# A change to a kernel

A Trainium2 kernel in Tile. Each change is traced through the code before it is run; then its result is given, and at the end why.

## The inputs

From the reference program:

~~~python
D_MODEL = 1024
BATCH = 1
SEQ = 512
DEPTH = 2
HEAD_DIM = 64
N_Q_HEADS = 8
N_KV_HEADS = 2
GQA_GROUP = N_Q_HEADS // N_KV_HEADS
WINDOW = 128
ROPE_THETA = 10000.0
RET_HEADS = 4
RET_QK_DIM = 128
RET_V_DIM = 2 * RET_QK_DIM
RET_CHUNK = 128
RET_THETA = 10000.0
D_FF = 4 * D_MODEL
EPS = 1e-6
ATT_Q = N_Q_HEADS * HEAD_DIM
ATT_KV = N_KV_HEADS * HEAD_DIM
RET_QK = RET_HEADS * RET_QK_DIM
RET_V = RET_HEADS * RET_V_DIM
SPLIT_SIZES = (ATT_Q, ATT_KV, ATT_KV, RET_QK, RET_QK, RET_V, RET_V, D_MODEL, D_MODEL)
W_IN = sum(SPLIT_SIZES)
SPLIT_POINTS = tuple(int(v) for v in np.cumsum(SPLIT_SIZES)[:-1])
kernel_name = "hybrid_swa_sink_retention_gated"
_drawn_inputs = setup_inputs
def setup_inputs(seed: int = 0) -> dict:
    key = jax.random.key(seed)
    ks = jax.random.split(key, 12)
    f32 = jnp.float32
    def nrm(k, shape, fan_in):
        return jax.random.normal(k, shape, f32) * (fan_in ** -0.5)
    return {
        "x": jax.random.normal(ks[0], (BATCH, SEQ, D_MODEL), f32),
        "g_mix": 1.0 + 0.05 * jax.random.normal(ks[1], (DEPTH, D_MODEL), f32),
        "w_in": nrm(ks[2], (DEPTH, D_MODEL, W_IN), D_MODEL),
        "sinks": 0.5 * jax.random.normal(ks[3], (DEPTH, N_Q_HEADS), f32),
        "w_a": nrm(ks[4], (DEPTH, ATT_Q, D_MODEL), ATT_Q),
        "w_b": nrm(ks[5], (DEPTH, RET_V, D_MODEL), RET_V),
        "w_out": nrm(ks[6], (DEPTH, D_MODEL, D_MODEL), D_MODEL),
        "g_mlp": 1.0 + 0.05 * jax.random.normal(ks[7], (DEPTH, D_MODEL), f32),
        "w_up": nrm(ks[8], (DEPTH, D_MODEL, D_FF), D_MODEL),
        "w_down": nrm(ks[9], (DEPTH, D_FF, D_MODEL), D_FF),
        "g_final": 1.0 + 0.05 * jax.random.normal(ks[10], (D_MODEL,), f32),
    }
def setup_inputs(seed=0):
    import zlib
    import numpy as np
    out = dict(_drawn_inputs(seed))
    spreads = {}
    factors = {'sinks': 7.584}
    for name, (base, spread) in spreads.items():
        noise = np.random.default_rng([zlib.crc32(name.encode()), seed]).standard_normal(out[name].shape)
        drawn = base * np.exp(spread * noise) if base else spread * noise
        out[name] = __import__('jax').numpy.asarray(drawn.astype(out[name].dtype))
    for name, factor in factors.items():
        out[name] = (out[name] * factor).astype(out[name].dtype)
    return out
~~~

## The kernel

This version passes the check below. Parts that the changes do not touch are left out, as marked.

~~~python
from contextlib import ExitStack
from functools import partial
import numpy as np
import concourse.bass as bass
import concourse.tile as tile
from concourse import mybir
from concourse._compat import with_exitstack
from concourse.masks import make_identity
F32 = mybir.dt.float32
F32R = mybir.dt.float32r
AF = mybir.ActivationFunctionType
ALU = mybir.AluOpType
AX = mybir.AxisListType
PSUM = bass.MemoryType.PSUM
P = 128
T = 512
D = 1024
KD = D // P
DEPTH = 2
NB = T // P
HEAD_DIM = 64
N_Q = 8
N_KV = 2
RET_HEADS = 4
RET_QK = 128
RET_V = 256
D_FF = 4096
EPS = 1e-6
MASKED = -3.0e38
O_Q = 0
O_K = O_Q + N_Q * HEAD_DIM
O_V = O_K + N_KV * HEAD_DIM
O_RQ = O_V + N_KV * HEAD_DIM
O_RK = O_RQ + RET_HEADS * RET_QK
O_RV = O_RK + RET_HEADS * RET_QK
O_RG = O_RV + RET_HEADS * RET_V
O_GA = O_RG + RET_HEADS * RET_V
O_GB = O_GA + D
N_IN = 46
UNIT = 1024
WARM = 10
PACE = 0.8
DEEP = 3
DELAY = 2
ASIDE = 48
FIRST_WIDE, LAST_WIDE = 6, 32
BETWEEN = (0, 2, 4, 5)
PARKED = ((("w_b", 0), ("w_b", 2), ("w_out", 6), ("w_up", 4), ("w_up", 6), ), (("w_b", 0), ("w_b", 2), ("w_out", 6), ("w_up", 4), ("w_up", 6), ))
PAIR_US, PLAIN_US = 2.45, 5.45
THREE = ()
BY_DMA = (
# ... lines 52 to 58 left out
H = T // 2
CROSSED = (0, 1, 4, 5, 2, 3, 6, 7)
def paired_rows(layer):
    return 6 if layer in THREE else 4
def unit_order(layer):
    def plain(name, *at):
        return [(name, i) for i in range(*at)]
    def pairs(src, *firsts):
        return [("pair", j, part, src) for j in firsts for part in range(4)]
# ... lines 68 to 82 left out
def mlp_sequence():
    seq = [("first", 0, 0), ("pair", 0, 2), ("pair", 0, 3)]
    for q in range(3):
        for i in range(4):
            seq += [("down", q, i), ("pair", q + 1, i)]
    return seq + [("last", 3, 0)]
def wide(chunk):
    return FIRST_WIDE <= chunk < LAST_WIDE
class Slots:
    def __init__(self, tiles):
        self.free = [[(t, i) for i in range(4)] for t in tiles]
    def one(self):
        part = [f for f in self.free if 0 < len(f) < 4]
        f = min(part, key=len) if part else next(f for f in self.free if f)
        return f.pop(0)
    def four(self):
        i = next(i for i, f in enumerate(self.free) if len(f) == 4)
        got, self.free[i] = self.free[i], []
        return got[0][0], got
    def give(self, *slots):
        for s in slots:
            own = [f for f in self.free if f and f[0][0] is s[0]]
            if own:
                own[0].append(s)
            else:
                next(f for f in self.free if not f).append(s)
def view(slot):
    return slot[0][:, slot[1], :]
@with_exitstack
def decoder(ctx, tc, xT, x_first, w_in, w_a, w_b, w_out, w_up, w_down, tables, decay, band, triangles, g_last, out):
    nc = tc.nc
    weights = {"w_in": w_in, "w_a": w_a, "w_b": w_b, "w_out": w_out, "w_up": w_up, "w_down": w_down}
    const = ctx.enter_context(tc.tile_pool(name="const", bufs=1))
    wpool = ctx.enter_context(tc.tile_pool(name="wpool", bufs=3))
    tmp = ctx.enter_context(tc.tile_pool(name="tmp", bufs=6))
    small = ctx.enter_context(tc.tile_pool(name="small", bufs=6))
    dram = ctx.enter_context(tc.tile_pool(name="dram", bufs=1, space=bass.MemoryType.DRAM))
    ps_mm = ctx.enter_context(tc.tile_pool(name="ps_mm", bufs=5, space=PSUM))
    ps_aux = ctx.enter_context(tc.tile_pool(name="ps_aux", bufs=3, space=PSUM))
    def f32(ap):
        return ap.bitcast(F32)
    def temp(name="t"):
        return tmp.tile([P, T], F32, tag="t", name=name)
    def big(name, dtype=F32):
        return tmp.tile([P, 2, T], dtype, tag="big", name=name, bufs=7)
    def bank(pool, name):
        return pool.tile([P, T], F32, tag=pool.name, name=name)
    n_gain, n_sink = 2 * DEPTH * KD, DEPTH * N_Q
    little_x = const.tile([P, P + KD * T], F32, name="x")
# ... lines 132 to 136 left out
    slots = Slots([const.tile([P, 4, T], F32R, name=f"r{i}") for i in range(14)])
    spill, aside = (dram.tile([P, KD, T], F32, name=n) for n in ("spill", "aside"))
    order = [(layer, *u) for layer in range(DEPTH) for u in unit_order(layer)]
    raws, parts, homes = {}, {}, []
    state = {"next": 0, "loaded": 0, "split": 0}
    def halves(i):
        return (slice(0, UNIT // 2), slice(UNIT // 2, UNIT)) if i < 3 else (slice(0, UNIT),)
    last_low = []
    def raw_tile():
        return wpool.tile([P, UNIT], F32, tag="raw", name="raw")
    x_next = [1]
    def load_x():
        k = x_next[0]
        x_next[0] += 1
        nc.sync.dma_start(x[:, k, :], xT[:, k, :])
    def load_until(n):
        while state["loaded"] < min(n, len(order)):
# ... lines 154 to 157 left out
            else:
                raws[i] = raw_tile()
                for at in halves(i):
                    queue = nc.scalar if i == 0 and at.start == 0 else nc.sync
                    load = queue.dma_start(raws[i][:, at], weights[name][layer, j][:, at]).ins
                    if queue is nc.sync:
# ... lines 164 to 166 left out
            state["loaded"] += 1
            if by_dma and by_dma[0][0] <= starts[i]:
                with tc.issue_after(last_load[0]):
                    add_up(*by_dma.pop(0)[1:])
    LEFT, RIGHT = slice(0, UNIT // 2), slice(UNIT // 2, UNIT)
    made = [(layer, *at) for layer, own in enumerate(PARKED) for at in own] + [(layer, *at) for _, layer, at in BY_DMA]
    park = {at: dram.tile([P, 4, T], F32, name="sums_%d_%s_%d" % at) for at in made}
    def is_parked(i):
        return order[i][1] == "pair" and (order[i][0], order[i][4], order[i][2]) in park
    starts, last_load = [0.0], []
    for u in order:
        starts.append(starts[-1] + (PAIR_US if u[1] == "pair" else PLAIN_US))
    by_dma = list(BY_DMA)
    def add_up(layer, at):
        src, j = at
        one, two = (weights[src][layer, j + a] for a in range(2))
        s = [park[layer, src, j][:, n, :] for n in range(4)]
        nc.sync.dma_start(s[0], two[:, RIGHT])
        nc.sync.dma_start(s[2], two[:, RIGHT])
        nc.gpsimd.dma_start(s[0], two[:, LEFT], accum_op=ALU.add)
        nc.gpsimd.dma_start(s[2], one[:, LEFT], accum_op=ALU.add)
        nc.gpsimd.dma_start(s[1], s[0])
        nc.gpsimd.dma_start(s[1], one[:, LEFT], accum_op=ALU.add)
        nc.gpsimd.dma_start(s[3], s[1])
        nc.gpsimd.dma_start(s[3], one[:, RIGHT], accum_op=ALU.add)
    def load_part(i):
        layer, _, j, part, src = order[i]
        one, two = (weights[src][layer, j + a] for a in range(2))
        if is_parked(i):
            sums = park[layer, src, j]
            raws[i] = raw_tile()
            sides = ((one[:, LEFT], sums[:, 0, :]), (sums[:, 1, :], one[:, RIGHT]), (sums[:, 2, :], sums[:, 3, :]), (two[:, LEFT],))
            for side, part_of in zip((LEFT, RIGHT), sides[part]):
                last_load[:] = [nc.sync.dma_start(raws[i][:, side], part_of).ins]
            return
# ... lines 202 to 206 left out
        elif part == 1:
            raws[i] = big("raw2").rearrange("p a t -> p (a t)")
            nc.sync.dma_start(raws[i][:, RIGHT], one[:, RIGHT])
    def raws_ahead(layer, src, j):
        two = [big("ahead").rearrange("p a t -> p (a t)") for _ in range(2)]
        for b, w in enumerate(two):
            nc.sync.dma_start(w, weights[src][layer, j + b])
        return two
    def sums_ahead(at, two):
        w1, w2 = two
        s1 = temp("ahead1")
        nc.vector.tensor_tensor(s1, w2[:, RIGHT], w2[:, LEFT], ALU.add)
        nc.vector.tensor_tensor(w2[:, RIGHT], w1[:, LEFT], w2[:, RIGHT], ALU.add)
        nc.vector.tensor_tensor(w1[:, LEFT], s1, w1[:, LEFT], ALU.add)
        nc.vector.tensor_tensor(w1[:, RIGHT], w1[:, RIGHT], w1[:, LEFT], ALU.add)
        for n, part in enumerate((s1, w1[:, LEFT], w2[:, RIGHT], w1[:, RIGHT])):
            nc.sync.dma_start(park[at][:, n, :], part)
    def add_part(i):
# ... lines 225 to 231 left out
        elif part == 2:
            raws[i] = big("raw3").rearrange("p a t -> p (a t)")
            w1, w2, z2 = raws[i - 2], raws[i + 1], raws[i - 1]
            nc.vector.tensor_tensor(raws[i][:, LEFT], w1[:, LEFT], w2[:, RIGHT], ALU.add)
            nc.vector.tensor_tensor(raws[i][:, RIGHT], z2[:, RIGHT], z2[:, LEFT], ALU.add)
    def split_until(n):
        while state["split"] < min(n, len(order)):
            i = state["split"]
            load_until(i + 3)
            paired = order[i][1] == "pair"
            if paired and not is_parked(i):
                add_part(i)
            raw = raws[i]
            if homes and i >= len(order) - len(homes):
                home = homes[len(order) - 1 - i]
                hi, lo = (home[:, 2 * a : 2 * a + 2, :].rearrange("p a t -> p (a t)") for a in range(2))
            else:
                first = (ASIDE, ASIDE) if paired else (0, 0)
                if paired and order[i][4] == "w_up" and wide(order[i][2]):
                    first = (ASIDE, 0)
                hi, lo = (
                    wpool.tile([P, UNIT + P], F32R, tag=n, name=n)[:, a : a + UNIT] for n, a in zip(("hi", "lo"), first)
                )
            for at in (LEFT,) if paired and order[i][3] == 3 else halves(i):
                if i == 0 and at.start == 0:
                    nc.vector.tensor_copy(hi[:, at], raw[:, at])
                else:
                    nc.scalar.activation(hi[:, at], raw[:, at], AF.Copy)
                last_low[:] = [nc.vector.tensor_tensor(lo[:, at], raw[:, at], f32(hi[:, at]), ALU.subtract).ins]
            raws.pop(i - 3 if paired and not is_parked(i) else i, None)
            parts[i] = (hi, lo)
            state["split"] += 1
    def unit(name, layer):
        i = state["next"]
        assert order[i][:2] == (layer, name), (order[i], layer, name)
        state["next"] += 1
        split_until(i + 3)
        return parts.pop(i)
# ... lines 270 to 272 left out
    ones = const.tile([P, P], F32R, name="ones")
# ... lines 274 to 277 left out
    for _ in range(WARM):
        nc.tensor.matmul(warm.rearrange("p (a b) -> p a b", b=P), ones, ones.unsqueeze(1).broadcast_to([P, 4, P]), start=True, stop=True)
    mask = const.tile([P, 2 * P], F32, name="mask")
    nc.sync.dma_start(mask, band)
    nc.sync.dma_start(keep, triangles)
    ident = const.tile([P, P], F32, name="ident")
# ... lines 284 to 289 left out
    def products(ps, pairs, start, stop, resume=False):
        n = len(pairs)
        for i, ((ah, al), (bh, bl)) in enumerate(pairs):
            more = {"skip_group_check": True} if resume else {}
            nc.tensor.matmul(ps, ah, bh, start=start and i == 0, stop=False, **more)
            nc.tensor.matmul(ps, ah, bl, start=False, stop=False, **more)
            nc.tensor.matmul(ps, al, bh, start=False, stop=stop and i == n - 1, **more)
    def split(hi, lo, src, scale=None):
        if scale is None:
            nc.scalar.activation(hi, src, AF.Copy)
            nc.vector.tensor_tensor(lo, src, f32(hi), ALU.subtract)
        else:
            nc.scalar.activation(hi, src, AF.Copy, scale=scale)
            nc.vector.scalar_tensor_tensor(lo, src, scale, f32(hi), ALU.mult, ALU.subtract)
    xs, x_homes = [], []
    def new_input():
        x_homes[:] = [slots.four() for _ in range(KD // 2)]
        xs[:] = [(x_homes[k // 2][0][:, k % 2, :], x_homes[k // 2][0][:, 2 + k % 2, :]) for k in range(KD)]
    def old_input():
        for t in x_homes:
            slots.give(*t[1])
    background = []
    credit = [0.0]
    def advance(rate=1.0):
        credit[0] += rate
        while credit[0] >= 1.0:
            credit[0] -= 1.0
            while background:
                try:
                    next(background[0])
                    break
                except StopIteration:
                    background.pop(0)
    def drain():
        while background:
            advance()
    def chunk(name, layer, moving, evacuate, rate=1.0):
        hi, lo = unit(name, layer)
        n = len(moving)
        ps = bank(ps_mm, "mm")
        pairs = [((hi[:, k * P : (k + 1) * P], lo[:, k * P : (k + 1) * P]), moving[k]) for k in range(n)]
        advance(rate)
        products(ps, pairs[: n // 2], True, False)
        advance(rate)
        products(ps, pairs[n // 2 :], False, True)
        evacuate(ps)
    def group(name, layer, moving, evacuates, meanwhile=None):
        banks = [bank(ps_mm, "mm") for _ in range(4)]
        for u in range(4):
            hi, lo = unit(name, layer)
            for j in range(2):
                k = 2 * u + j
                for c, ps in enumerate(banks):
                    cols = slice(j * T + c * P, j * T + (c + 1) * P)
                    products(ps, [((hi[:, cols], lo[:, cols]), moving[k])], k == 0, k == KD - 1)
            if meanwhile and u in meanwhile:
                meanwhile[u]()
        return [partial(evacuate, ps) for ps, evacuate in zip(banks, evacuates)]
    def all_of(steps):
        for step in steps:
            step()
    def two_chunks(name, layer, moving, evacuates):
        banks = [bank(ps_mm, "mm") for _ in range(2)]
        for u in range(2):
            hi, lo = unit(name, layer)
            for j in range(4):
                k = 4 * u + j
                for c, ps in enumerate(banks):
                    cols = slice((2 * j + c) * P, (2 * j + c + 1) * P)
                    products(ps, [((hi[:, cols], lo[:, cols]), moving[k])], k == 0, k == KD - 1)
        for ps, evacuate in zip(banks, evacuates):
            evacuate(ps)
    def square_sum(acc, src, first):
        if first:
            nc.scalar.activation(acc, src, AF.Square)
        else:
            sq = temp("sq")
            nc.scalar.activation(sq, src, AF.Square)
            nc.vector.tensor_tensor(acc, acc, sq, ALU.add)
    def sum_parts(acc, folded=True):
        sh = tmp.tile([P, T], F32R, tag="sh", name="sh", bufs=1)
        if folded:
            upper, lower = slice(0, P // 2), slice(P // 2, P)
            rest = temp("rest")[upper, :]
            nc.scalar.activation(rest, acc[lower, :], AF.Copy)
            nc.vector.tensor_tensor(rest, rest, acc[upper, :], ALU.add)
            split(sh[upper, :], sh[lower, :], rest)
            return [sh]
        sl = tmp.tile([P, T], F32R, tag="sl", name="sl", bufs=1)
        split(sh, sl, acc)
        return [sh, sl]
    def inverse_rms_apart(both, n, dest):
        ps = bank(ps_aux, "ssq")
        for i, part in enumerate(both):
            nc.tensor.matmul(ps, ones, part, start=i == 0, stop=i == len(both) - 1)
        own = temp("own")[:, :P]
        for b in range(NB):
            rows, cols = slice(32 * b, 32 * b + 32), slice(b * P, (b + 1) * P)
            nc.scalar.activation(own[rows, :], ps[rows, cols], AF.Sqrt, bias=eps[rows, :], scale=1.0 / n)
        nc.vector.reciprocal(own, own)
        row = dram.tile([NB, P], F32, tag="row", name="row", bufs=2)
        nc.sync.dma_start(row, own[0 : P : P // NB, :])
        nc.sync.dma_start(dest, row.rearrange("b t -> (b t)").unsqueeze(0).broadcast_to([P, T]))
    def inverse_rms_halved(both, n, dest):
        ps = bank(ps_aux, "ssq")
        for i, part in enumerate(both):
            nc.tensor.matmul(ps, ones, part, start=i == 0, stop=i == len(both) - 1)
        own = temp("own")[:, : T // 2]
        sides = [(slice(a * P // 2, (a + 1) * P // 2), slice(a * T // 2, (a + 1) * T // 2)) for a in range(2)]
        for rows, cols in sides:
            nc.scalar.activation(own[rows, :], ps[rows, cols], AF.Sqrt, bias=eps[rows, :], scale=1.0 / n)
        nc.vector.reciprocal(own, own)
        for rows, cols in sides:
            for there, _ in sides:
                nc.scalar.activation(dest[there, cols], own[rows, :], AF.Copy)
    def inverse_rms(both, n, dest):
        ps = bank(ps_aux, "ssq")
        for i, part in enumerate(both):
            nc.tensor.matmul(ps, ones, part, start=i == 0, stop=i == len(both) - 1)
        nc.scalar.activation(dest, ps, AF.Sqrt, bias=eps, scale=1.0 / n)
        nc.vector.reciprocal(dest, dest)
    acc_of = {}
    def scaled_input(k, which):
        split(*xs[k], x[:, k, :], gain[:, which * KD + k : which * KD + k + 1])
    def squared_input(k, which):
        if k == 0:
            acc_of[which] = tmp.tile([P, T], F32, tag="acc", name="acc", bufs=1)
        square_sum(acc_of[which], x[:, k, :], k == 0)
    class Rms:
        def __init__(self, which, folded):
            self.which, self.folded = which, folded
        def prepare(self):
            self.parts = sum_parts(acc_of.pop(self.which), self.folded)
        def finish(self):
            self.value = tmp.tile([P, T], F32, tag="rstd", name="rstd", bufs=2)
            (inverse_rms if self.folded else inverse_rms_halved)(self.parts, D, self.value)
    def end(layer, uT):
        homes.extend(slots.four()[0] for _ in range(4))
        gains = [temp("gains") for _ in range(2)]
        for f in range(2):
            nc.sync.dma_start(gains[f], g_last[:, f * T : (f + 1) * T])
        two = [big("x0") for _ in range(2)]
        x0 = [two[b // 2][:, b % 2, :] for b in range(NB)]
        sums = [small.tile([P, 8], F32, tag="st", name="st") for _ in range(NB)]
        def turned(f, b, at=slice(0, T)):
            pt = bank(ps_aux, "xT")[:, : at.stop - at.start]
            for i, c in enumerate(range(at.start // P, at.stop // P)):
                nc.tensor.transpose(pt[:, i * P : (i + 1) * P], x[:, 4 * f + c, b * P : (b + 1) * P], ident)
            return pt
        def multiply(ps, k, b, weights, start, stop, resume=False, at=slice(0, T)):
            hi, lo = weights
            cols, rows = slice((k % 2) * T + at.start, (k % 2) * T + at.stop), slice(b * P, (b + 1) * P)
            products(ps, [(tuple(m[:, rows] for m in uT[k]), (hi[:, cols], lo[:, cols]))], start, stop, resume)
# ... lines 443 to 445 left out
        for u in range(4):
            weights = unit("w_down", layer)
            split_until(state["next"] + 2 + u)
            for j in range(2):
                k = 2 * u + j
                for b, ps in enumerate(banks):
                    multiply(ps, k, b, weights, k == 0, k == KD - 1)
        H = T // 2
        steps = [(b, at) for b in range(NB) for at in ((slice(0, T),) if b < NB - 1 else (slice(0, H), slice(H, T)))]
        def seeded(b, at):
            ps = bank(ps_mm, "mm")[:, : at.stop - at.start]
            nc.scalar.activation(ps, turned(1, b, at), AF.Copy)
            return ps
# ... lines 459 to 466 left out
        for i, (b, at) in enumerate(steps):
# ... lines 468 to 490 left out
    def layer_body(layer):
        g_mix, g_mlp = 2 * layer, 2 * layer + 1
        rms_mix, rms_mlp = Rms(g_mix, True), Rms(g_mlp, False)
        def rstd():
            return rms_mix.value
        def forms_home():
            t = slots.four()
            form = t[0].rearrange("p a (b t) -> p (a b) t", t=H).rearrange("p (j k s) t -> p j k s t", k=2, s=2)
            return t, form
        def sum_input(by_form, b, ks):
            (b11, b12), (b21, b22) = ((t[:, :, :H], t[:, :, H:]) for t in b)
            f = [big("sums").rearrange("p a (b t) -> p (a b) t", t=H) for _ in range(2)]
            t1, t2, t3, t4 = f[0][:, 0:2, :], f[0][:, 2:4, :], f[1][:, 0:2, :], f[1][:, 2:4, :]
            def parts_of_forms(j):
                t = by_form[2 * (j // 2) + ks // 2]
                return [t[:, :, :, s, :] for s in range(2)]
            nc.vector.tensor_tensor(t1, b12, b11, ALU.subtract)
            nc.vector.tensor_tensor(t2, b22, t1, ALU.subtract)
            split(*parts_of_forms(0), f[0].rearrange("p (j k) t -> p j k t", k=2), -1.0)
            nc.vector.tensor_tensor(t3, b22, b12, ALU.subtract)
            nc.vector.tensor_tensor(t4, t2, b21, ALU.subtract)
            split(*parts_of_forms(2), f[1].rearrange("p (j k) t -> p j k t", k=2))
        def scaled_pair(ks, which):
            b = [big("xg") for _ in range(2)]
            for part, g in ((0, ks), (1, ks + 4)):
                for i in range(2):
                    col = which * KD + g + i
                    nc.scalar.activation(b[part][:, i, :], x[:, g + i, :], AF.Copy, scale=gain[:, col : col + 1])
            return b
        def form_of(by_form):
            return lambda j: [by_form[2 * (j // 2) + k // 2][:, j % 2, k % 2, :, :] for k in range(4)]
        def block(half, tokens):
            at = slice(tokens * H, tokens * H + H)
            return [x_homes[k // 2][0][:, k % 2 :: 2, at] for k in range(4 * half, 4 * half + 4)]
        FIRST, SECOND = slice(0, H), slice(H, T)
        def narrow_pair(pool, step, form, block, put):
            def multiply(ps, weights, left, moving, start=True):
                hi, lo = weights
                cols = [slice((0 if left else 4 * P) + k * P, (0 if left else 4 * P) + (k + 1) * P) for k in range(4)]
                pairs = [((hi[:, c], lo[:, c]), m if isinstance(m, tuple) else (m[:, 0, :], m[:, 1, :])) for c, m in zip(cols, moving)]
                products(ps, pairs, start, True, not start)
            b, a, e = (bank(pool, "mm")[:, :H] for _ in range(3))
            eu, z = temp("eu"), big("z")
            part = unit("pair", layer)
            multiply(a, part, True, block(0, 0))
# ... lines 536 to 558 left out
        def scaled_tables(i):
            raw, t = big("rawtab"), big("tab")
            nc.sync.dma_start(raw, tables[:, 2 * i : 2 * i + 2, :])
            nc.vector.tensor_tensor(t, raw, rstd().unsqueeze(1).broadcast_to([P, 2, T]), ALU.mult)
            return [t[:, j, :] for j in range(2)]
        def rotate(ps, tabs, early=False):
            a, b = temp("rot"), temp("rot2")
            nc.scalar.activation(b[0:64, :], ps[64:128, :], AF.Copy)
            nc.scalar.activation(b[64:128, :], ps[0:64, :], AF.Copy)
            if early:
                nc.scalar.activation(a, ps, AF.Copy)
            nc.vector.tensor_tensor(a, a if early else ps, tabs[0], ALU.mult)
            nc.vector.tensor_tensor(b, b, tabs[1], ALU.mult)
            nc.vector.tensor_tensor(a, a, b, ALU.add)
            return a
# ... lines 574 to 581 left out
        rcol = small.tile([P, NB], F32, tag="rcol", name="rcol", bufs=2)
        def stats():
            rms_mix.finish()
            attn_tabs.extend(scaled_tables(0))
        def squares():
            for k in range(KD):
                squared_input(k, g_mix)
        def stats_first():
            rms_mix.prepare()
            stats()
        def rstd_columns():
            for b in range(NB):
                own = temp("sm")[:, :P]
                nc.vector.tensor_tensor_reduce(
                    own, rstd()[:, b * P : (b + 1) * P], ident, 1.0, 0.0, ALU.mult, ALU.add, rcol[:, b : b + 1]
                )
        def beside(g, stack, src):
            for s in range(2):
                own, other = 64 * s + 32 * g, 64 * s + 32 - 32 * g
                nc.sync.dma_start(f32(stack)[other : other + 32, :], f32(src)[own : own + 32, :])
        def put_k(ps):
            r = rotate(ps, attn_tabs, layer == 0)
            lo = big("klo")[:, 0, :]
            for g in range(N_KV):
                nc.scalar.activation(kh[g], r, AF.Copy)
            nc.vector.tensor_tensor(lo, r, f32(kh[0]), ALU.subtract)
            for g in range(N_KV):
                nc.vector.tensor_scalar(kl[g], lo, half[:, g : g + 1], None, ALU.mult)
                beside(g, kh[g], kh[g])
        def put_v(ps):
            r = big("v")[:, 0, :]
            if layer == 0:
                nc.scalar.activation(r, ps, AF.Copy)
            nc.vector.tensor_tensor(r, r if layer == 0 else ps, rstd(), ALU.mult)
            v_box.append(r)
        def turn_v():
            r = v_box.pop()
            pt = bank(ps_aux, "vT")
            for b in range(NB):
                nc.tensor.transpose(pt[:, b * P : (b + 1) * P], r[:, b * P : (b + 1) * P], ident)
            for g in range(N_KV):
                own, other = slice(64 * g, 64 * g + 64), slice(64 - 64 * g, 128 - 64 * g)
                src = pt.rearrange("p (b e) -> p b e", e=P)[:, :, own]
                both = v_both[g].rearrange("p (b e) -> p b e", e=P)
                high = v_high[g].rearrange("p (b e) -> p b e", e=P)
                split(both[:, :, own], both[:, :, other], src)
                nc.scalar.activation(high[:, :, own], src, AF.Copy)
        qlo = []
        def put_q(c):
            def put(ps):
                r = rotate(ps, attn_tabs, layer == 0 and c < 2)
                if c % 2 == 0:
                    qlo[:] = [big("qlo")]
                lo = qlo[0][:, c % 2, :]
                for g in range(N_KV):
                    nc.scalar.activation(q_s[g][:, c, :], r, AF.Copy)
                nc.vector.tensor_tensor(lo, r, f32(q_s[0][:, c, :]), ALU.subtract)
                for g in range(N_KV):
                    beside(g, q_s[g][:, c, :], lo)
            return put
# ... lines 642 to 653 left out
        def attention():
# ... lines 655 to 676 left out
            def weighted(n):
                at = slice(n * P, (n + 1) * P)
                both = big("whole")
                rest, whole = both[:, 0, :], both[:, 1, :]
                for g in range(N_KV):
                    own, other = slice(64 * g, 64 * g + 64), slice(64 - 64 * g, 128 - 64 * g)
# ... lines 683 to 690 left out
                    nc.scalar.activation(rest[own, :], po[other, :], AF.Copy)
                    nc.vector.tensor_tensor(whole[own, :], po[own, :], rest[own, :], ALU.add)
                split(a_h[:, :, at], a_l[:, :, at], whole.rearrange("p (c q) -> p c q", q=P))
            for n in range(NB):
                w = P if n == 0 else 2 * P
                keys = slice(0, P) if n == 0 else slice((n - 1) * P, (n + 1) * P)
                at = slice(n * P, (n + 1) * P)
                for c in range(4):
# ... lines 699 to 709 left out
                    if c % 2 == 0:
                        two = big("sm")
                    sm = two[:, c % 2, :]
                    if n == 0:
# ... lines 714 to 718 left out
                    st = small.tile([P, 8], F32, tag="st", name="st")
# ... lines 720 to 742 left out
                    nc.vector.tensor_tensor(s3[:, :, :P], s3[:, :, :P], factors, ALU.mult)
                    if ready and c == 1 + DELAY:
                        weighted(ready.pop())
                    if c % 2 == 1:
                        pend.append((n, c - 1, two))
                    if c % 2 == 1 and len(pend) > 1:
                        done = pend.pop(0)
                        transposed(*done)
                        if done[1] == 2:
                            ready.append(done[0])
                    yield
            while pend:
# ... lines 755 to 760 left out
        last_exp = []
        background.append(attention())
        def gate(dest):
            def put(ps):
                nc.vector.tensor_tensor(dest, ps, rstd(), ALU.mult)
                nc.scalar.activation(dest, dest, AF.Sigmoid)
            return put
        mixed = [x[:, c, :] for c in range(KD)]
        def put_gate(c):
            def put(ps):
                nc.vector.tensor_tensor(mixed[c], ps, rstd(), ALU.mult)
            return put
# ... lines 773 to 776 left out
        def put_ret(box, h):
            def put(ps):
                if not ret_tabs:
                    ret_tabs.extend(scaled_tables(1))
                hi, lo = slots.one(), slots.one()
                split(view(hi), view(lo), rotate(ps, ret_tabs))
                box[h] = (hi, lo)
            return put
        def qk(h, rate=1.0, between=lambda: None):
            chunk("w_in", layer, xs, put_ret(rk, h), rate)
            between()
            chunk("w_in", layer, xs, put_ret(rq, h), rate)
# ... lines 789 to 809 left out
        def put_rg(i):
            def put(ps):
                if i % 2 == 0:
                    two = rg_tiles[i // 2] = big("z")
                    rg[i], rg_next[i + 1] = two[:, 0, :], two[:, 1, :]
                else:
                    rg[i] = rg_next.pop(i)
                nc.vector.tensor_tensor(rg[i], ps, rstd(), ALU.mult)
                if i >= 4:
                    silu(i)
            return put
        def silu(i):
            nc.scalar.activation(rg[i], rg[i], AF.Silu)
        ret = {}
        def at(both, part, j):
            if j == NB - 1:
                return view(both[0][2])[:, T // 2 + part * P : T // 2 + (part + 1) * P]
            return view(both[part][j])[:, : T - j * P]
        class Head:
            def __init__(self, h):
                self.h = h
            def scores(self, js):
                h = self.h
                if js[0] == 0:
                    self.dm = tmp.tile([P, T], F32, tag="acc", name="dm", bufs=1)
# ... lines 835 to 837 left out
                for j in js:
# ... lines 839 to 842 left out
                    (tile_h, at_h), (tile_l, at_l) = rq[h]
                    if j == NB - 1 and tile_h is tile_l and at_l > at_h:
                        both = tile_h[:, at_h : at_l + 1 : at_l - at_h, j * P :]
                        nc.tensor.matmul(ps[:, : 2 * P], kh_[:, rows], both, start=True, stop=True)
# ... lines 847 to 860 left out
            def outputs(self, e):
# ... lines 862 to 873 left out
                if e == 0:
                    self.both = big("rr")
                r = self.both[:, e, :]
                nc.scalar.activation(r, ps, AF.Copy)
# ... lines 878 to 880 left out
                nc.scalar.activation(q, r, AF.Square)
                self.rr.append(r)
                self.sq.append(q)
                if e == 1:
                    slots.give(*self.s[0], *self.s[1])
# ... lines 886 to 890 left out
            def norm(self):
                self.inv = temp("inv")
                (inverse_rms if self.h == 3 else inverse_rms_apart)(self.parts, RET_V, self.inv)
            def finish(self):
                h = self.h
                for e in range(2):
                    z = rg.pop(2 * h + e)
                    nc.vector.tensor_tensor(z, z, self.inv, ALU.mult)
                    nc.vector.tensor_tensor(z, self.rr[e], z, ALU.mult)
                    hi, lo = slots.one(), slots.one()
                    split(view(hi), view(lo), z)
                    ret[2 * h + e] = (hi, lo)
        def retention(pair):
# ... lines 904 to 929 left out
            for i in (pair, pair + 2):
                homes_r[i] = forms_home()
                by_form_r[i] = homes_r[i][1]
            sum_input(by_form_r, [rg_tiles[2 * pair], rg_tiles[2 * pair + 1]], 2 * pair)
        homes_r, by_form_r = [None] * 4, [None] * 4
        qk(0, PACE)
# ... lines 936 to 938 left out
        def load_ahead():
            if to_load:
                to_sum.append((to_load[0], raws_ahead(*to_load.pop(0))))
        load_ahead()
        load_ahead()
# ... lines 944 to 950 left out
        def ahead():
            if to_sum:
                with tc.issue_after(last_low[0]):
                    sums_ahead(*to_sum.pop(0))
            load_ahead()
# ... lines 956 to 958 left out
        for u in range(4):
            hi, lo = unit("w_a", layer)
            for j in range(2):
# ... lines 962 to 964 left out
                for k in range(4):
                    cols = slice(k * 256 + j * P, k * 256 + (j + 1) * P)
                    pairs.append(((hi[:, cols], lo[:, cols]), aT[k]))
                products(ps, pairs, True, True)
                nc.vector.tensor_tensor(mixed[c], mixed[c], ps, ALU.mult)
            if u != 2:
                ahead()
        for t in a_t:
            slots.give(*t[1])
        background.append(retention(0))
        qk(2)
        qk(3)
        values(1)
        drain()
        background.append(retention(1))
        for i in range(4, 8):
            chunk("w_in", layer, xs, put_rg(i), 1.25)
        gates, gate_tiles, fresh = [], [], []
        def put_aside(c):
            def put(ps):
                if c % 2 == 0:
                    fresh[:] = [big("gb")]
                gate(fresh[0][:, c % 2, :])(ps)
                if c % 2:
                    nc.sync.dma_start(aside[:, c - 1 : c + 1, :], fresh[0])
            return put
# ... lines 991 to 994 left out
        def gate_tile():
            c = len(gates)
            two = big("gate")
            nc.sync.dma_start(two, aside[:, c : c + 2, :])
            gate_tiles.append(two)
            gates.extend(two[:, j, :] for j in range(2))
        ms = {}
        def split_mixed(c, m):
            hi, lo = slots.one(), slots.one()
            split(view(hi), view(lo), m)
            ms[CROSSED[c]] = (hi, lo)
        def put_mixed(c):
            def put(ps):
                m = gates[c]
                nc.vector.tensor_tensor(m, ps, m, ALU.mult)
                nc.vector.tensor_tensor(m, m, mixed[CROSSED[c]], ALU.add)
                split_mixed(c, m)
            return put
        rT = [tuple(view(s) for s in ret[k]) for k in range(KD)]
        delayed = []
        def delayed_step():
            turn = iter(range(6))
            def step(ins):
                now = next(turn)
                if now in (2, 4) and delayed:
                    with tc.issue_after(ins):
                        delayed.pop(0)()
            return step
        def mixed_pair(c):
            gate_tile()
            two, own = gate_tiles[c // 2], CROSSED[c]
            def put(i, at, src, z, sign=1.0):
                if sign < 0:
                    return nc.vector.scalar_tensor_tensor(two[:, i, at], src, sign, two[:, i, at], ALU.mult, ALU.mult)
                return nc.vector.tensor_tensor(two[:, i, at], two[:, i, at], src, ALU.mult)
            narrow_pair(ps_aux if c == 0 else ps_mm, delayed_step(), form_of(by_form_r), block_r, put)
            nc.vector.tensor_tensor(two, two, x[:, own : own + 2, :], ALU.add)
            delayed.extend(partial(split_mixed, c + i, gates[c + i]) for i in range(2))
        def block_r(half, tokens):
            at = slice(tokens * H, tokens * H + H)
            return [tuple(m[:, at] for m in rT[CROSSED[k]]) for k in range(4 * half, 4 * half + 4)]
        for c in (0, 2):
            mixed_pair(c)
        homes_m = [forms_home(), None, forms_home(), None]
        by_form_m = [h and h[1] for h in homes_m]
        delayed.append(partial(sum_input, by_form_m, gate_tiles[:2], 0))
        if layer in THREE:
            mixed_pair(4)
        all_of(delayed)
        delayed.clear()
        for t, _ in homes_r:
# ... lines 1046 to 1053 left out
        by_form_m[:] = [h[1] for h in homes_m]
        sum_input(by_form_m, gate_tiles[2:], 2)
        source = xT if layer == 0 else spill
        for c in range(KD):
            nc.sync.dma_start(x[:, c, :], source[:, c, :])
        new_input()
        def next_input(c):
            scaled_input(c, g_mlp)
            squared_input(c, g_mlp)
        def put_x(c):
            def put(ps):
                nc.vector.tensor_tensor(x[:, c, :], x[:, c, :], ps, ALU.add)
                delayed.append(partial(next_input, c))
            return put
        def add_to_x(c):
            def put(i, at, src, z, sign=1.0):
                own = x[:, c + i, at] if isinstance(i, int) else x[:, c : c + 2, at]
                return nc.vector.tensor_tensor(own, own, src, ALU.add if sign > 0 else ALU.subtract)
            return put
        mT = [tuple(view(s) for s in ms[k]) for k in range(KD)]
        def block_m(half, tokens):
            at = slice(tokens * H, tokens * H + H)
            return [tuple(m[:, at] for m in mT[k]) for k in range(4 * half, 4 * half + 4)]
# ... lines 1077 to 1084 left out
        for t, _ in homes_m:
            slots.give(*t[1])
        def positive(i, at, src, z, sign=1.0):
            factor = rms_mlp.value[:, at]
            if not isinstance(i, int):
                factor = factor.unsqueeze(1).broadcast_to([P, 2, H])
            return nc.vector.scalar_tensor_tensor(z[:, i, at], src, 0.0, factor, ALU.max if sign > 0 else ALU.min, ALU.mult)
        homes_x = [forms_home() for _ in range(4)]
        by_form = [h[1] for h in homes_x]
        form = form_of(by_form)
        up = [[] for _ in range(4)]
        up_tiles = [[] for _ in range(4)]
        up_slots = [[] for _ in range(4)]
        def put_up(ps):
            t = temp("up")
            nc.vector.scalar_tensor_tensor(t, ps, 0.0, rms_mlp.value, ALU.max, ALU.mult)
            nc.scalar.activation(t, t, AF.Square)
            hi, lo = slots.one(), slots.one()
            split(view(hi), view(lo), t)
            up[0].append((view(hi), view(lo)))
            up_slots[0].extend((hi, lo))
        def up_home():
            if any(len(f) == 4 for f in slots.free):
                t, own = slots.four()
                return t[:, 0:2, :], t[:, 2:4, :], own
            return big("uhi", F32R), big("ulo", F32R), []
        def wide_pair(first, close, pool, step):
            def multiply(ps, weights, left, moving, start=True):
                hi, lo = weights
                more = {} if start else {"skip_group_check": True}
                both = ps.rearrange("p (s t) -> p s t", t=H)
                for k, m in enumerate(moving):
                    c = slice((0 if left else 4 * P) + k * P, (0 if left else 4 * P) + (k + 1) * P)
                    nc.tensor.matmul(both, hi[:, c], m, start=start and k == 0, stop=False, **more)
                    nc.tensor.matmul(ps[:, :H], lo[:, c], m[:, 0, :], start=False, stop=k == 3 and start, **more)
            def total(dest, ps, other, sign):
                if sign < 0:
                    nc.vector.scalar_tensor_tensor(dest, ps, sign, other, ALU.mult, ALU.subtract)
                else:
                    nc.vector.tensor_tensor(dest, ps, other, ALU.add)
            def join(dest, ps, sign=1.0):
                side = temp("side")[:, :H]
                nc.scalar.activation(side, ps[:, H:], AF.Copy)
                total(dest, ps[:, :H], side, sign)
            def join_copied(dest, ps, u, sign=1.0):
                nc.vector.tensor_tensor(u[:, :H], u[:, :H], u[:, H:], ALU.add)
                nc.vector.tensor_tensor(u[:, :H], u[:, :H], ps[:, H:], ALU.add)
                total(dest, ps[:, :H], u[:, :H], sign)
            b, a, e = (bank(pool, "mm") for _ in range(3))
            eu, bu, z = temp("eu"), temp("bu"), big("z")
            part = unit("pair", layer)
            multiply(a, part, True, block(0, 0))
            if first:
                nc.tensor.matmul(b, part[0][:, :P], xs[0][0], start=True, stop=True)
            ins = nc.vector.tensor_copy(b, a).ins if close else nc.scalar.activation(b, a, AF.Copy).ins
            step(ins)
            multiply(e, part, False, form(0))
            ins = nc.scalar.activation(eu, e, AF.Copy).ins
            step(ins)
            part = unit("pair", layer)
            multiply(b, part, True, form(1), False)
            ins = nc.scalar.activation(bu, b, AF.Copy).ins
            step(ins)
            multiply(a, part, False, block(1, 0), False)
            join(z[:, 0, :H], a)
            step(ins)
            part = unit("pair", layer)
            multiply(b, part, True, form(2), False)
            join_copied(z[:, 1, H:], b, eu, -1.0)
            step(ins)
            multiply(e, part, False, block(1, 1), False)
            join_copied(z[:, 0, H:], e, bu)
            step(ins)
            part = unit("pair", layer)
            multiply(b, part, True, form(3), False)
            for half in (1, 0):
                at = slice(half * H, half * H + H)
                if half == 0:
                    join(z[:, 1, at], b, -1.0)
                factor = rms_mlp.value[:, at].unsqueeze(1).broadcast_to([P, 2, H])
                nc.vector.scalar_tensor_tensor(z[:, :, at], z[:, :, at], 0.0, factor, ALU.max, ALU.mult)
            return z
        def pair(q, i, late):
            c = 8 * q + 2 * i
            pool = ps_aux if i % 2 == 0 else ps_mm
            turn = iter(range(7))
            def step(ins):
                now = next(turn)
                while late and now == BETWEEN[4 - len(late)]:
                    with tc.issue_after(ins), tc.issue_after(last_low[0]):
                        late.pop(0)()
            z = wide_pair(c == FIRST_WIDE + 2, i == 0 and q > 1, pool, step) if wide(c) else narrow_pair(pool, step, form, block, positive)
            all_of(late)
            late.clear()
            hi, lo, own = up_home()
            up_tiles[q].append((hi, lo))
            for i in range(2):
                nc.scalar.activation(z[:, i, :], z[:, i, :], AF.Square)
                split(hi[:, i, :], lo[:, i, :], z[:, i, :])
                up[q].append((hi[:, i, :], lo[:, i, :]))
            up_slots[q].extend(own)
        def put_down(c, last=False):
            def put(ps):
                nc.vector.tensor_tensor(x[:, c, :], x[:, c, :], ps, ALU.add)
                if last:
                    scaled_input(c, g_mix + 2)
                    squared_input(c, g_mix + 2)
                    nc.sync.dma_start(spill[:, c, :], x[:, c, :])
            return put
        def first_hooks():
            def at1():
                rms_mlp.finish()
                sum_input(by_form, scaled_pair(2, g_mlp), 2)
            return {0: lambda: (rms_mlp.prepare(), sum_input(by_form, scaled_pair(0, g_mlp), 0)), 1: at1}
        def last_quarter(q):
            new_input()
            homes_u = [forms_home() for _ in range(4)]
            by_form_u = [h[1] for h in homes_u]
            def block_u(half, tokens):
                at = slice(tokens * H, tokens * H + H)
                return [tuple(m[:, at] for m in up[q][k]) for k in range(4 * half, 4 * half + 4)]
            def sum_up(ks):
                whole = [big("up") for _ in range(2)]
                for z, (hi, lo) in zip(whole, up_tiles[q][ks // 2 :: 2]):
                    nc.vector.tensor_tensor(z, f32(hi), f32(lo), ALU.add)
                sum_input(by_form_u, whole, ks)
            def close(c):
                scaled_input(c, g_mix + 2)
                squared_input(c, g_mix + 2)
                nc.sync.dma_start(spill[:, c, :], x[:, c, :])
            waiting = []
            def spread():
                turn = iter(range(6))
                def step(ins):
                    if next(turn) in (1, 2, 4) and waiting:
                        with tc.issue_after(ins):
                            waiting.pop(0)()
                return step
            evacuates = [put_down(c) for c in range(4)]
            all_of(group("w_down", layer, up[q], evacuates, {0: partial(sum_up, 0), 1: partial(sum_up, 2)}))
            waiting.extend(partial(close, c) for c in range(4))
            for c in (4, 6):
                narrow_pair(ps_aux if c == 4 else ps_mm, spread(), form_of(by_form_u), block_u, add_to_x(c))
                waiting.extend(partial(close, c + i) for i in range(2))
            all_of(waiting)
            slots.give(*up_slots[q])
            for t, _ in homes_u:
                slots.give(*t[1])
        for what, q, i in mlp_sequence():
            if what == "first":
                late = group("w_up", layer, xs, [put_up] * 4, first_hooks())
            elif what == "pair":
                pair(q, i, late)
                if (q, i) == (3, 3):
                    old_input()
                    for t, _ in homes_x:
                        slots.give(*t[1])
            elif what == "down":
                two_chunks("w_down", layer, up[q], [put_down(2 * i), put_down(2 * i + 1)])
                if i == 3:
                    slots.give(*up_slots[q])
            elif layer == DEPTH - 1:
                end(layer, up[q])
            else:
                last_quarter(q)
    new_input()
    scaled_input(0, 0)
    split_until(1)
    for u in (2, 3):
        for k in (2 * u - 3, 2 * u - 2):
            scaled_input(k, 0)
        split_until(u)
    for k in range(5, KD):
        scaled_input(k, 0)
    for layer in range(DEPTH):
        layer_body(layer)
def _by_chunk(w, cols):
    return w[:, cols].reshape(-1, P, len(cols)).transpose(1, 0, 2)
def _units_group(w, cols):
    t = _by_chunk(w, cols)
    return [t[:, 2 * u : 2 * u + 2].reshape(P, UNIT) for u in range(4)]
def _units_twos(w):
    units = []
    for i in range(0, w.shape[1], 2 * P):
        t = _by_chunk(w, np.arange(i, i + 2 * P))
        units += [t[:, 4 * u : 4 * u + 4].reshape(P, UNIT) for u in range(2)]
    return units
def _units_chunks(w, cols):
    n = UNIT // (w.shape[0] // P)
    return [_by_chunk(w, cols[i : i + n]).reshape(P, UNIT) for i in range(0, len(cols), n)]
# ... lines 1275 to 1282 left out
    def pairs(o, h):
        return np.concatenate([o + h * RET_QK + 2 * r(64) + s for s in range(2)])
    def qk(h):
        return _units_chunks(w, pairs(O_RK, h)) + _units_chunks(w, pairs(O_RQ, h))
# ... lines 1287 to 1298 left out
def _crossed(cols):
    return cols.reshape(KD, P)[list(CROSSED)].reshape(-1)
def _swapped(u):
    return np.concatenate([u[:, UNIT // 2 :], u[:, : UNIT // 2]], 1)
def _out_units(w):
    r = np.arange
    units = _units_twos(w[_crossed(r(D))][:, : 2 * P])
    return units + [_swapped(u) if i % 2 else u for i, u in enumerate(_units_chunks(w, 2 * P + r(D - 2 * P)))]
def _ret_units(w, layer):
    cols, n = _crossed(np.arange(D)), paired_rows(layer) * P
    paired = _units_chunks(w[cols], cols[:n])
    return [_swapped(u) if i % 2 else u for i, u in enumerate(paired)] + _units_chunks(w, cols[n:])
def _up_units(w):
    units = _units_group(w, np.arange(T))
    for i, u in enumerate(_units_chunks(w, np.arange(T, D_FF))):
        units.append(np.concatenate([u[:, UNIT // 2 :], u[:, : UNIT // 2]], 1) if i % 2 else u)
    return units
def _down_units(w, last):
    units = []
    for q in range(4):
        rows = w[q * D : (q + 1) * D]
        if q < 3:
            units += _units_twos(rows)
        elif last:
            units += _units_group(rows, np.arange(T)) + _units_group(rows, T + np.arange(T))
        else:
            units += _half_grouped(rows)
    return units
def _half_grouped(w):
    r = np.arange
    paired = _units_chunks(w, T + r(T))
    return _units_group(w, r(T)) + [_swapped(u) if i % 2 else u for i, u in enumerate(paired)]
def _stack(w, of):
    return np.ascontiguousarray(np.stack([np.stack(of(m)) for m in w]))
def _tables():
# ... lines 1334 to 1336 left out
    ang = pos[None, :] * np.tile(inv, 4)[:, None]
    sign = np.where(np.arange(P) < 64, f(-1), f(1))[:, None]
    steps = np.append(np.arange(63, dtype=f) * (f(1) / f(63)), f(1))
    theta = f(1.0) / np.power(10000.0, steps.astype(np.float64)).astype(f)
    ang_r = pos[None, :] * np.tile(theta, 2)[:, None]
# ... lines 1342 to 1348 left out
    before = np.arange(P)[None, :] < np.arange(P)[:, None]
# ... lines 1350 to 1375 left out
def kernel(**inputs):
# ... lines 1377 to 1380 left out
    args = {
        n: nc.dram_tensor(f"{n}_in", a.shape, mybir.dt.from_np(a.dtype), kind="ExternalInput").ap()
        for n, a in arrays.items()
    }
    out = nc.dram_tensor("y_out", (T, D), F32, kind="ExternalOutput").ap()
# ... lines 1386 to 1391 left out
~~~

## The check

Each version is built for the chip and then run in the instruction-level simulator with its race detector on. The run must end, and the outputs must be finite and agree with the reference within bounds. A version can fail by a data race, a semaphore race, a deadlock, NaN or inf, wrong values, a read of memory that it has not written, or a refusal by the build. The simulator fills memory that was never written with NaN and refuses most reads of bytes that still belong to an earlier tile. Tile gives a tile its slot at its first write; tiles of one tag take their slots in the order in which the code first writes them, while other ready work may be reordered; a deadlock over slots is found when the kernel is built.

## Change 1, to the kernel above

~~~diff
--- before.py
+++ after.py
@@ -1177,7 +1177,7 @@
             all_of(late)
             late.clear()
             hi, lo, own = up_home()
-            up_tiles[q].append((hi, lo))
+            up_tiles[q].append(z)
             for i in range(2):
                 nc.scalar.activation(z[:, i, :], z[:, i, :], AF.Square)
                 split(hi[:, i, :], lo[:, i, :], z[:, i, :])
@@ -1204,10 +1204,7 @@
                 at = slice(tokens * H, tokens * H + H)
                 return [tuple(m[:, at] for m in up[q][k]) for k in range(4 * half, 4 * half + 4)]
             def sum_up(ks):
-                whole = [big("up") for _ in range(2)]
-                for z, (hi, lo) in zip(whole, up_tiles[q][ks // 2 :: 2]):
-                    nc.vector.tensor_tensor(z, f32(hi), f32(lo), ALU.add)
-                sum_input(by_form_u, whole, ks)
+                sum_input(by_form_u, up_tiles[q][ks // 2 :: 2], ks)
             def close(c):
                 scaled_input(c, g_mix + 2)
                 squared_input(c, g_mix + 2)
@@ -1216,7 +1213,7 @@
             def spread():
                 turn = iter(range(6))
                 def step(ins):
-                    if next(turn) in (1, 2, 4) and waiting:
+                    if next(turn) in (2, 4) and waiting:
                         with tc.issue_after(ins):
                             waiting.pop(0)()
                 return step
~~~

### Trace

1. Hunks in order.
 - `pair`: `up_tiles[q].append(z)` stores the fp32 `big` tile `[P, 2, T]` in place of `(hi, lo)`.
 - `sum_up`: two `big("up")` tiles and their DVE adds go; `sum_input` now reads the stored `z` tiles `up_tiles[q][ks // 2 :: 2]`. Tag `big`, `bufs=7`.
 - `spread`: `waiting` callbacks run at turns 2 and 4, no longer at 1.

2. Contents of the stored tile. `z` comes from `narrow_pair` or `wide_pair`. `pair` writes both halves with `nc.scalar.activation(z[:, i, :], z[:, i, :], AF.Square)`, then `split` only reads them. Quarter 3 has c = 24, 26, 28, 30, all wide, and `return z` hands over `[P, 2, T]`. The old value was hi + lo of the same number, so z is at least as accurate. The inner loop variable `i` changes no index of `up_tiles`. Values close here.

3. Indices. `up_tiles[3]` is [Z0, Z1, Z2, Z3]. ks=0 gives [Z0, Z2] (chunks 0,1,4,5); ks=2 gives [Z1, Z3]. Same pairing as before; `sum_input` unpacks two. The operands are SBUF fp32 for DVE, all starting at partition 0. Legal.

4. Lifetimes. Formerly each z died at its second `split`. Do four z tiles fit in tag `big` until `sum_up`? Z0 and Z2 now live to `sum_up(0)`, Z1 and Z3 to `sum_up(2)`. Quarters 0 to 2 never read `up_tiles`, and layer 1 goes to `end`, so only layer 0's quarter 3 matters.

5. Other `big` tiles held then: `up_home` falls back to `big("uhi", F32R), big("ulo", F32R)` when no group of four is free. Count of the 14 slot tiles: `new_input` 4, `homes_x` 4, leaving 6, taking the earlier slots as returned (some of that code is left out).
 - Quarter 0: four `put_up` take 8 singles = 2 tiles; pairs (0,2), (0,3) take 2. Left 2.
 - (1,0), (1,1): left 0. (1,2): `big`. `down` (0,3) returns 4; (1,3): left 3.
 - (2,0), (2,1), (2,2): left 0. `down` (1,3) returns 3; (2,3): left 2.
 - (3,0), (3,1): left 0. (3,2): `uhi`, `ulo` from `big`. `down` (2,3) returns 4; (3,3): left 3.
 After `old_input` and `homes_x` return 8, 11 are free; `new_input` and `homes_u` take 8. That fits.

6. When do `uhi`/`ulo` of (3,2) end? They are `up[3][4]` and `up[3][5]`, read by `group` at u=2 and by `block_u(1, ...)` in both narrow pairs of `last_quarter`. So they are live at `sum_up(0)`, which runs after unit 0.

7. `sum_input` at `sum_up(0)`: live are Z0, Z1, Z2, Z3, uhi, ulo = 6. `f` is two more `big` tiles. t1 = b12 - b11 is the first write of f[0]: slot 7. Then `t3` = b22 - b12 is the first write of f[1], the eighth. Can one of the seven be released before it?
 - Z0 holds b12, which t3 itself reads.
 - Z2 holds b22 and b21, read by t3 and t4.
 - f[0] holds t2, read by t4.
 - Z1, Z3 are read by `sum_up(2)`, whose own `f` tiles are first written after f[1] in tag order.
 - uhi, ulo wait for `block_u` in the narrow pairs. Before its last `block_u` read each narrow pair multiplies by a form that `sum_up(2)` helps to make, and that call's own `f` tiles are first written after f[1].
 None can be released. The wait closes on itself.

8. Check against the old code: uhi, ulo, two `up`, two `sums` = 6, leaving one. That fits 7. Raw tiles of the pair units (`load_part`, partly left out) can only add to the new count; f[1] lacks a slot even with none of them.

9. Could reordering help? Other ready work may move, but tiles of one tag are first written in code order, and every reader that would free a slot depends on t3 or on a later `big` tile. No schedule escapes.

10. `spread` hunk: `waiting` starts with four `close` calls; two turns per pair run four, and `all_of(waiting)` runs the rest. `close(4)` and `close(5)` are appended after `add_to_x(4)`. Their `x` reads follow the writes in code order, and Tile generates the semaphores. `next_input` tiles `xs` come from the `new_input` of this quarter. Closed.

11. Weighing: values and indices hold. The slot demand on `big` is eight against `bufs=7` at `sum_up(0)` in layer 0, on every schedule. The remaining doubt is the slot count behind `uhi`/`ulo`, which rests on partly unseen returns. The forecast is a deadlock over slots, found when the kernel is built.

Verdict before the run: it deadlocks (chance of passing: 6 in 100).

### Result

The version deadlocked.

~~~text
DeadlockException: Deadlock detected!
Tile sums_6444 (needed by I-6449, InstTensorTensor from kernel.py::510) is waiting for a slot of tag 'big' of pool 'tmp' (bufs=7); all of that tag's slots are held by sums_6443, uhi_6226, ulo_6227, z_5774, z_5950, z_6126, z_6304.
Tile hi_6600 (needed by I-6602, InstActivation from kernel.py::259) is waiting for a slot of tag 'hi' (without tag= or offset=, a tile's tag is its name) of pool 'wpool' (bufs=3); all of that tag's slots are held by hi_6497, hi_6527, hi_6567.
Tile raw_6635 (needed by I-6636, InstDMACopy from kernel.py::200) is waiting for a slot of tag 'raw' (without tag= or offset=, a tile's tag is its name) of pool 'wpool' (bufs=3); all of that tag's slots are held by raw_6525, raw_6564, raw_6597.
If the tiles on a line above must be live at the same time, raise bufs= for their tag or give some of them another tag.
  line 1383, in kernel: with tile.TileContext(nc, schedule_with_timeline_sim=True) as tc:
~~~

## Trying a fix

Step 7 holds: `sums_6444` is `f[1]`, waiting while `sums_6443`, four `z` and `uhi`/`ulo` fill `big`. The repair must drop one tile without losing a kept `z`: after the first `split`, only `t2` is needed, so `t3` and `t4` can reuse `f[0]`.

~~~diff
--- before.py
+++ after.py
@@ -500,5 +500,5 @@
         def sum_input(by_form, b, ks):
             (b11, b12), (b21, b22) = ((t[:, :, :H], t[:, :, H:]) for t in b)
-            f = [big("sums").rearrange("p a (b t) -> p (a b) t", t=H) for _ in range(2)]
+            f = [big("sums").rearrange("p a (b t) -> p (a b) t", t=H)] * 2
             t1, t2, t3, t4 = f[0][:, 0:2, :], f[0][:, 2:4, :], f[1][:, 0:2, :], f[1][:, 2:4, :]
             def parts_of_forms(j):
~~~

Demand at `sum_up(0)` falls from eight to seven, exactly `bufs=7`. `t3` overwrites `t1` only after the first `split` has read it, and `t4` subtracts `b21` from `t2` in place, element for element. Z0 and Z2 then free slots for `sum_up(2)`. The new waits point backward in code order and SBUF does not grow. Every caller of `sum_input` gets the reuse; a further `big` tile in left-out code is the remaining risk, a small one. Chance of passing: 90 in 100.

The patched version passed the check.

The patch cures the fault: the check passed, though the patched version was not run on a chip. It keeps all of change 1. Dropping a tile was one choice and not the only one, as "must" had it: the message also names a larger `bufs` or another tag, though whether SBUF has room for either is not shown. The patch gives up some freedom of order: in every call of `sum_input`, `t3` now waits until the first `split` has read `t1`, and `t4` until it has read `t2`. Reuse confined to `sum_up`'s calls would spare the other callers. The `(2, 4)` hunk was not tested alone.

## Why change 1 failed

The deciding rule is that a first write waits for a free slot of its tag, in code order, and that a holder whose last read depends on that write frees nothing. It comes from the stated check and `bufs=7`. Before the change, each `z` of quarter 3 ended at its second `split`, and `sum_up` rebuilt only the two tiles that its own call read.

On a chip. The build stops while the instructions are being ordered, so no program exists and nothing reaches a chip.

The trace in hindsight. The forecast was right. Step 7 decided it, on the holder count of steps 4 to 6. Step 5 said its slot returns were partly unseen; the holders in the message settle that `big` was used for exactly one pair of quarter 3.

Step 10 is false in "`next_input` tiles `xs`": the callbacks in `last_quarter` are `close`, which calls `scaled_input`. `next_input` belongs to the earlier `put_x`. Step 10's "two turns per pair run four" also rests on `narrow_pair`, partly left out. The change to `(2, 4)` stands in the patched version, which passed.

To carry over. When a change keeps a rotating tile for a later reader in place of copies made on demand, count every live tile of that tag at each first write of that tag until the kept tile's last read, including those a fallback such as `up_home` takes from the same tag. Where the count exceeds `bufs`, check whether any holder's last read can run without that first write.
